# A change to a kernel

A Trainium2 kernel in Tile. Each change is traced through the code before it is run; then its result is given, and at the end why.

## The inputs

From the reference program:

~~~python
D_MODEL = 1024
BATCH = 1
SEQ = 256
DEPTH = 2
N_MEM = 256
RMS_EPS = 1e-6
N_SUBNORMS = 6
ML_HEADS = 4
ML_QK_DIM = D_MODEL // 2 // ML_HEADS
ML_V_DIM = D_MODEL // ML_HEADS
ML_CHUNK = 64
ML_GATE_CAP = 15.0
ML_IN_WIDTH = 2 * ML_HEADS * ML_QK_DIM + 2 * D_MODEL + 2 * ML_HEADS
SB_HEADS = 16
SB_HEAD_DIM = D_MODEL // SB_HEADS
SB_BLOCK = 128
XA_HEADS = 4
XA_HEAD_DIM = D_MODEL // XA_HEADS
D_FF = -(-8 * D_MODEL // (3 * 256)) * 256
N_ML_LAYERS = (DEPTH + 1) // 2
N_SB_LAYERS = DEPTH // 2
DEPTH_2 = 1
CHUNK = 64
Q_BLOCK = 128
EPS = 1e-6
HG_HEADS = 4
HG_DK = 128
HG_DV = 128
HG_WIDTH = HG_HEADS * HG_DK
FOX_HEADS = 8
FOX_DH = 64
FOX_WIDTH = FOX_HEADS * FOX_DH
MEM_HEADS = 4
MEM_DH = 128
MEM_WIDTH = MEM_HEADS * MEM_DH
N_BRANCH = 3
D_FF_2 = 2816
CONV_W = 3
IN_SPLITS = (HG_WIDTH, HG_WIDTH, HG_WIDTH, HG_WIDTH,
             FOX_WIDTH, FOX_WIDTH, FOX_WIDTH, FOX_HEADS,
             MEM_WIDTH, N_BRANCH * D_MODEL)
_drawn_inputs = setup_inputs
def setup_inputs(seed=0):
    out = dict(first_inputs(seed))
    for name, value in second_inputs(seed + 1).items():
        if name != "x":
            out[name + "_2"] = value
    return out
def setup_inputs(seed=0):
    import zlib
    import numpy as np
    out = dict(_drawn_inputs(seed))
    spreads = {}
    factors = {'ml_head_gain': 2.983,
     'mem_2': 2.677,
     'norm_mix_g_2': 8.0,
     'norm_mem_g_2': 8.0,
     'hgrn_lb_logits_2': 8.0,
     'hgrn_norm_g_2': 8.0,
     'fox_f_bias_2': 8.0,
     'fox_q_norm_g_2': 8.0,
     'fox_k_norm_g_2': 8.0,
     'mem_q_norm_g_2': 8.0,
     'mem_k_norm_g_2': 8.0,
     'norm_ffn_g_2': 8.0,
     'ffn_conv_b_2': 27.442}
    for name, (base, spread) in spreads.items():
        noise = np.random.default_rng([zlib.crc32(name.encode()), seed]).standard_normal(out[name].shape)
        drawn = base * np.exp(spread * noise) if base else spread * noise
        out[name] = __import__('jax').numpy.asarray(drawn.astype(out[name].dtype))
    for name, factor in factors.items():
        out[name] = (out[name] * factor).astype(out[name].dtype)
    return out
~~~

## The kernel

This version passes the check below. Parts that the changes do not touch are left out, as marked.

~~~python
from collections import deque
import concourse.bass as bass
from concourse import mybir
from concourse.masks import make_identity
F32 = mybir.dt.float32
F32R = mybir.dt.float32r
BF16 = mybir.dt.bfloat16
U8 = mybir.dt.uint8
AF = mybir.ActivationFunctionType
ALU = mybir.AluOpType
AX = mybir.AxisListType
P = 128
D = 1024
FF = 2816
NEG = -1.0e30
TINY = 2.0 ** -63
EPS = 1e-6
EXP_LN = "natural_log_exp_and_others"
MM = 0.2135
class Slot:
    def __init__(self, v=None):
        self.v = v
class Halves:
    def __init__(self, n, apply=False):
        self.s = [[Slot() for _ in range(n)] for _ in range(2)]
        self.r = [Slot(), Slot()]
        self.apply = apply
        self.tiles = {}
    def __getitem__(self, h):
        return self.s[h]
    def tile(self, net, b):
        if b not in self.tiles:
            self.tiles[b] = [net.t2([P, 2, 2 * P], F32R) for _ in range(2)]
        return self.tiles[b]
    def deliver(self, h, b):
        self.s[h][b].v = [t[:, :, h * P : h * P + P] for t in self.tiles[b]]
class Net:
    LEAD = 9.0
    LEAD_DMA = 16.0
    WARM = 5, 3, 2
    def __init__(self, tc, ins, out, ctx, stop=99):
        self.tc, self.nc, self.ins, self.out, self.stop = tc, tc.nc, ins, out, stop
        pool = lambda **k: ctx.enter_context(tc.tile_pool(**k))
        self.wraw = pool(name="wraw", bufs=5)
        self.whl = pool(name="whl", bufs=10)
        self.act = pool(name="act", bufs=37)
        self.cst = pool(name="cst", bufs=1)
        self.gns = pool(name="gns", bufs=2)
        self.sml = pool(name="sml", bufs=24)
        self.hst = pool(name="hst", bufs=3)
        self.psm = pool(name="psm", bufs=4, space=bass.MemoryType.PSUM)
        self.pst = pool(name="pst", bufs=4, space=bass.MemoryType.PSUM)
        self.n = 0
        self.now = 0.0
        self.main = 0.0
        self.inside = False
        self.side = []
        self.steps = []
        self.wplan = []
        self.plan = 0.0
    def pe(self, us, main=False):
        self.now += us
        if main:
            self.main += us
            self.feed()
            self.poll()
    def spawn(self, gen):
        self.n += 1
        self.side.append((self.now, self.n, gen))
        self.poll()
    def resume(self, k):
        t, n, gen = self.side.pop(k)
        self.now = max(self.now, t)
        self.inside = True
        try:
            d = next(gen)
            self.side.append((self.now + d, n, gen))
        except StopIteration:
            pass
        self.inside = False
    def poll(self):
        if self.inside:
            return
        while True:
            due = [(t, n, k) for k, (t, n, _) in enumerate(self.side) if t <= self.now]
            if not due:
                return
            self.resume(min(due)[2])
    def get(self, slot):
        while isinstance(slot, Slot):
            while slot.v is None:
                assert self.side, "nothing left that could deliver"
                self.resume(min((t, n, k) for k, (t, n, _) in enumerate(self.side))[2])
            slot = slot.v
        return slot
    @staticmethod
    def until(*slots):
        while any(s.v is None for s in slots):
            yield 0.4
    def feed(self):
        while self.loads and self.loads[0][0] - self.main < self.LEAD_DMA:
            self.feed_load()
        while self.splits and self.splits[0][0] - self.main < self.LEAD:
            self.feed_split()
    def feed_load(self):
        p = self.loads.popleft()[1]
        p["raw"] = self.load(*p["spec"])
    def feed_split(self):
        p = self.splits.popleft()[1]
        p["hl"] += self.split_weight(p["raw"])
    def step(self, us, fn):
        self.steps.append(fn)
        self.plan += us
    def weight(self, ap, r0, nk, c0, ncol, us=None):
        c = dict(hl=[], nk=nk)
        st = 2 if ncol > 256 else 4
        for k in range(0, nk, st):
            p = dict(spec=(ap, r0 + k * P, min(st, nk - k), c0, ncol), hl=c["hl"])
            self.wplan.append((self.plan + k * (us or 3 * MM * ncol / 512), p))
        return c
    def go(self):
        self.loads, self.splits = deque(self.wplan), deque(self.wplan)
        self.start()
        for fn in self.steps:
            fn()
        while self.side:
            self.resume(min((t, n, k) for k, (t, n, _) in enumerate(self.side))[2])
    def ahead(self):
        return self.tc.high_priority(offset=60)
    def name(self, s):
        self.n += 1
        return f"{s}{self.n}"
    def t2(self, shape=(P, 512), dt=F32):
        return self.act.tile(list(shape), dt, tag="t2", name=self.name("t"))
    def const(self, shape, dt, s):
        return self.cst.tile(list(shape), dt, tag=s, name=s)
    def small(self, n, dt=F32):
        return self.sml.tile([P, n], dt, tag="s", name=self.name("s"))
    def acc(self):
        return self.psm.tile([P, 512], F32, tag="mm", name=self.name("mm"))
    def bank(self):
        return self.pst.tile([P, 512], F32, tag="tr", name=self.name("tr"))
    def load(self, ap, r0, nk, c0, ncol):
        raw = self.wraw.tile([P, nk, ncol], F32, tag="raw", name=self.name("raw"))
        self.nc.sync.dma_start(
            out=raw, in_=ap[r0 : r0 + nk * P, c0 : c0 + ncol].rearrange("(k p) c -> p k c", p=P)
        )
        return raw
    def split_weight(self, raw):
        hi = self.whl.tile(list(raw.shape), F32R, tag="hi", name=self.name("hi"))
        lo = self.whl.tile(list(raw.shape), F32R, tag="lo", name=self.name("lo"))
        self.nc.scalar.copy(hi, raw)
        self.nc.vector.tensor_sub(lo, raw, hi.bitcast(F32))
        return [(hi[:, j, :], lo[:, j, :]) for j in range(raw.shape[1])]
    def fetch(self, out, ap, late=False):
        d = self.nc.sync.dma_start(out=out, in_=ap)
        if late:
            self.tc.keep_in_program_order(d)
    def gain(self, row, late=False):
        g = self.gns.tile([P, D], F32, tag="g", name=self.name("g"))
        self.fetch(g, row.partition_broadcast(P), late)
        return g
    def prod(self, out, xs, chunk, first, last, k0=0):
        nc = self.nc
        us = MM * out.shape[1] / 512
        hl = chunk["hl"]
        nk = chunk["nk"]
        g = self.get(xs[0])[0].shape[1]
        for j in range(0, nk, 2):
            ks = range(j, min(j + 2, nk))
            for k in ks:
                wh, wl = hl[k]
                a = self.get(xs[(k0 + k) // g])[0][:, (k0 + k) % g, :]
                nc.tensor.matmul(out, lhsT=a, rhs=wh, start=first and k == 0, stop=False)
                nc.tensor.matmul(out, lhsT=a, rhs=wl, start=False, stop=False)
            for k in ks:
                b = self.get(xs[(k0 + k) // g])[1][:, (k0 + k) % g, :]
                nc.tensor.matmul(out, lhsT=b, rhs=hl[k][0], start=False, stop=last and k == nk - 1)
                self.pe(3 * us, True)
    def project(self, xT, ap, blocks, use, kt=8, skew=True, bank=None, mixed=False):
        ks = range(0, kt, 4)
        blocks = [b if isinstance(b, tuple) else (b, 512) for b in blocks]
        acc = {}
        def one(h, i, c, k0):
            width = blocks[i][1]
            def run():
                if k0 == 0:
                    acc[h, i] = (bank or self.acc)()
                ps = acc[h, i]
                self.prod(ps[:, :width], xT[h], c, k0 == 0, k0 + 4 >= kt, k0)
                if k0 + 4 >= kt:
                    use(h, i, ps, *([self.get(xT.r[h])] if isinstance(xT, Halves) else []))
            self.step(3 * MM * c["nk"] * width / 512, run)
        ws = {}
        order = [(h, i) for h in range(2) for i in range(len(blocks))]
        if not skew:
            order = [(h, i) for i in range(len(blocks)) for h in range(2)]
        for h, i in order:
            if i not in ws:
                t = self.plan
                ws[i] = []
                for k0 in ks:
                    ws[i].append(self.weight(ap, k0 * P, min(4, kt - k0), *blocks[i]))
                    self.plan += 3 * MM * min(4, kt - k0) * blocks[i][1] / 512
                self.plan = t
            if not (mixed and i == 0):
                for c, k0 in zip(ws[i], ks):
                    one(h, i, c, k0)
            elif h == 0:
                for c, k0 in zip(ws[i], ks):
                    for j in range(2):
                        one(j, i, c, k0)
    def project_T(self, xT, ap, blocks, use, kt=8, bank=None):
        us = 1.5 * MM
        def one(i, j, ws):
            def run():
                ps = (bank or self.acc)()
                for c in range(2):
                    out, cs = ps[:, c * 256 : c * 256 + 256], slice((2 * j + c) * P, (2 * j + c + 1) * P)
                    for k in range(kt):
                        wh, wl = [w[:, cs] for w in ws[k // 4]["hl"][k % 4]]
                        for h in range(2):
                            self.get(xT[h][k // 2])
                        xh, xl = [t[:, k % 2, :] for t in xT.tiles[k // 2]]
                        self.nc.tensor.matmul(out, lhsT=wh, rhs=xh, start=k == 0, stop=False)
                        self.nc.tensor.matmul(out, lhsT=wh, rhs=xl, start=False, stop=False)
                        self.nc.tensor.matmul(out, lhsT=wl, rhs=xh, start=False, stop=k == kt - 1)
                        self.pe(us, True)
                use(i, j, ps)
            self.step(2 * kt * us, run)
        for i, (c0, width) in enumerate(blocks):
            t = self.plan
            ws = []
            for k0 in range(0, kt, 4):
                ws.append(self.weight(ap, k0 * P, min(4, kt - k0), c0, width, us))
                self.plan += us * 4
            self.plan = t
            for j in range(width // 256):
                one(i, j, ws)
    def do(self, fn):
        self.step(0.0, fn)
    def transpose4(self, src, n=4):
        ps = self.bank()
        for i in range(n):
            self.nc.tensor.transpose(ps[:, i * P : (i + 1) * P], src(i), self.ident)
            self.pe(0.107)
        return ps
    def split(self, ps, n=4, scale=None):
        nc = self.nc
        hi, lo = self.t2([P, n, P], F32R), self.t2([P, n, P], F32R)
        v = ps[:, : n * P].rearrange("p (k t) -> p k t", k=n)
        if scale is None:
            nc.scalar.copy(hi, v)
            nc.vector.tensor_sub(lo, v, hi.bitcast(F32))
        else:
            nc.scalar.activation(hi, v, AF.Copy, scale=scale)
            nc.vector.scalar_tensor_tensor(lo, v, scale, hi.bitcast(F32), ALU.mult, ALU.subtract)
        return hi, lo
    def tsplit(self, t, n=4):
        return self.split(self.transpose4(lambda i: t[:, i * P : (i + 1) * P], n), n)
    def to_T(self, t, scale=None):
        nc = self.nc
        n = t.shape[1] // P
        tp = self.transpose4(lambda j: t[:, j * P : (j + 1) * P], n)
        r = self.t2([P, n, P])
        v = tp[:, : n * P].rearrange("p (k t) -> p k t", k=n)
        if scale is None:
            nc.vector.tensor_copy(r, v)
        else:
            nc.vector.tensor_scalar(r, v, scale, None, ALU.mult)
        return r
    def mmf(self, out, lhsT, rhs, start, stop, **kw):
        self.nc.tensor.matmul(out, lhsT=lhsT, rhs=rhs, start=start, stop=stop, **kw)
        self.pe(rhs.shape[-1] / 600.0)
    def rstd(self, a, b=None):
        nc = self.nc
        n = a.shape[1]
        e, r = self.small(n), self.small(n)
        if b is None:
            nc.gpsimd.tensor_scalar(e, a, EPS, None, ALU.add)
        else:
            nc.gpsimd.tensor_scalar(e, a, EPS, b, ALU.add, ALU.add)
        nc.gpsimd.tensor_tensor(r, e, self.mhalf[:, :n], ALU.pow)
        return r
    def square(self, x, scale, acc):
        junk = self.jnk.tile([P, 512], BF16, tag="junk", name=self.name("junk"))
        self.nc.scalar.activation(junk[:, : x.shape[1]], x, AF.Square, scale=scale, accum_out=acc)
    @staticmethod
    def cols2(x):
        return [x[:, b * 512 : b * 512 + 512] for b in range(2)]
    def norm_T(self, x, g, out, h, late=False):
        nc = self.nc
        def factor():
            ms = self.small(2)
            for b in range(2):
                self.square(x[b], 1.0 / 32.0, ms[:, b : b + 1])
            return self.rstd(ms[:, 0:1], ms[:, 1:2])
        xs = x
        if not late:
            f = factor()
            out.r[h].v = 1.0 if out.apply else f
        if out.apply:
            xs = [self.t2(), self.t2()]
            for b in range(2):
                nc.vector.tensor_scalar(xs[b], x[b], f, None, ALU.mult)
            yield 3.6
        for b in range(2):
            ps = self.transpose4(lambda i: xs[b][:, i * P : (i + 1) * P])
            if late and b == 0:
                yield 0.0
            with self.ahead():
                self.fill(ps, out, h, 2 * b, self.gcols[:, g + 4 * b : g + 4 * b + 4])
            yield 0.3
        if late:
            out.r[h].v = factor()
    def fill(self, ps, out, h, b0=0, gain=None):
        nc = self.nc
        v = [self.v4(ps)[:, 2 * c : 2 * c + 2, :] for c in range(2)]
        hl = [[t[:, :, h * P : h * P + P] for t in out.tile(self, b0 + c)] for c in range(2)]
# ... lines 320 to 355 left out
    def g_norm(l, i):
        return (l * 6 + i) * 8
    def gain_cols(self, loads, c0):
        n = sum(v.shape[0] for v in loads)
        rows = self.t2([n, P])
        i = 0
        for v in loads:
            self.nc.sync.dma_start(out=rows[i : i + v.shape[0], :], in_=v)
            i += v.shape[0]
        yield 8.0
        ps = self.bank()
        self.nc.tensor.transpose(ps[:, :n], rows, self.ident[:n, :n])
        self.pe(0.107)
        self.nc.vector.tensor_copy(self.gcols[:, c0 : c0 + n], ps[:, :n])
    def select(self, view, pattern, base, cm, op, fill=0.0):
        self.nc.gpsimd.affine_select(
            out=view, in_=view, pattern=pattern, compare_op=op, fill=fill, base=base, channel_multiplier=cm
        )
    def constants(self):
        nc = self.nc
        self.mhalf = self.const([P, 16], F32, "mhalf")
        nc.vector.memset(self.mhalf, -0.5)
        self.ident = self.const([P, P], F32, "ident")
        make_identity(nc, self.ident)
# ... lines 380 to 388 left out
        def lower(name, op, v):
            f = self.t2([P, P])
            nc.gpsimd.memset(f, v)
            if op is not None:
                self.select(f, [[-1, P]], 0, 1, op)
            r = self.const([P, P], F32R, name)
            nc.vector.tensor_copy(r, f)
            return r
# ... lines 397 to 399 left out
        def mask(name, pattern, base, cm, op):
            f = self.t2([P, P])
            nc.gpsimd.memset(f, 0.0)
            self.select(f, pattern, base, cm, op, NEG)
            r = self.const([P, 4, P], BF16, name)
            for i in range(4):
                nc.vector.tensor_copy(r[:, i, :], f)
            return r
# ... lines 408 to 410 left out
    def addmask(self, ps, m, **kw):
        self.nc.tensor.matmul(ps, lhsT=self.identb, rhs=m, start=False, stop=True, **kw)
    def table(self, name):
        self.tc.keep_in_program_order(self.nc.scalar.preload_act_table_set(name))
    def v4(self, t):
        return t.rearrange("p (k t) -> p k t", k=4)
    def out_norm(self, x, g_post, g_next, w, y, nxt, kt=8):
        gs = {}
        def gains():
            gs["p"], gs["n"] = self.gain(g_post), g_next
        self.do(gains)
        slots = {h: [Slot(), Slot()] for h in range(2)}
        def use(h, i, ps):
            slots[h][i].v = ps
            if i == 0:
                self.spawn(self.chain_norm(x[h], slots[h], gs, nxt, h))
        self.project(y, w, [0, 512], use, kt=kt)
    def chain_norm(self, x, banks, gs, out, h):
        yield from self.residual(x, banks, gs["p"])
        yield from self.norm_T(self.cols2(x), gs["n"], out, h)
    def mlstm(self, xT, y):
        nc, ins = self.nc, self.ins
        w = ins["ml_w_in"][0]
        S = lambda: [Slot(), Slot()]
# ... lines 435 to 437 left out
        def pre():
            g["bias"] = self.const([P, 8], F32, "mlb")
            self.fetch(g["bias"], ins["ml_b_gate"][0].partition_broadcast(P), True)
            g["gain"] = self.gain(ins["ml_head_gain"][0], True)
        def qk(h, i, ps, r):
            self.spawn(chain_qk(h, i, ps, r))
        def chain_qk(h, i, ps, r):
            t = self.t2()
            nc.scalar.mul(t, ps, r)
            yield 2.0
            (qT, kT)[i][h].v = self.to_T(t)
        def gates(h, i, ps, r):
            gg, t = self.small(8), self.small(8)
            nc.vector.scalar_tensor_tensor(gg, ps[:, 256:264], r, g["bias"], ALU.mult, ALU.add)
            nc.scalar.activation(t, gg, AF.Tanh, scale=1.0 / 15.0)
            th[h].v = t
            if h == 1:
                self.spawn(self.mlstm_decay(th, dec))
        def v(h, i, ps, r):
            t = self.t2()
            nc.scalar.mul(t, ps, r)
            vv[h][i].v = t
        blocks = [(2816, 264), (2048, 512), (2560, 256)]
        def o(h, i, ps, r, i0=1):
            i += i0
            if i == 0:
                gates(h, i, ps, r)
            c, w = blocks[i][0] - 2048, min(blocks[i][1], 512 - blocks[i][0] % 512)
            if i < 2:
                og[h][1 - i].v = self.t2()
            t = og[h][c // 512].v[:, c % 512 : c % 512 + w]
            nc.scalar.activation(t, ps[:, :w], AF.Sigmoid, scale=r)
            nc.vector.tensor_mul(t, t, g["gain"][:, c : c + w])
            if i == 2:
                self.spawn(self.mlstm_out(h, dec, qT, kT, vv, og, y))
        self.project(xT, w, [0], qk, skew=False, mixed=True)
        self.do(pre)
        self.project(xT, w, [512], lambda h, i, ps, r: qk(h, 1, ps, r), skew=False)
        self.project(xT, w, blocks[:1], lambda *a: o(*a, i0=0), skew=False)
        memT = self.memnorm(ins["mem"], self.G_MEM, True)
        self.project(xT, w, [1024, 1536], v, skew=False)
        self.project(xT, w, blocks[1:], o, skew=False)
        return memT
    def mlstm_decay(self, th, dec):
# ... lines 482 to 573 left out
        def run():
            for m in range(2):
                self.spawn(chain(m))
        def chain(m):
            x = [self.t2(), self.t2()]
            for b in range(2):
                self.fetch(x[b], mem[0, m * P : (m + 1) * P, b * 512 : b * 512 + 512], late)
            yield 8.0
            yield from self.norm_T(x, gain, res, m)
        self.do(run)
        return res
    def mem_kT(self, memT, ap, c0, nblk):
        res = [Slot() for _ in range(2 * nblk)]
        def use(i, j, ps):
            t = self.t2([P, 2, 256])
            self.nc.scalar.copy(t, ps.rearrange("p (k t) -> p k t", k=2))
            res[2 * i + j].v = t
        self.project_T(memT, ap, [(c0 + b * 512, 512) for b in range(nblk)], use)
        return res
    def mem_v(self, memT, ap, c0, nblk):
        res = [[Slot() for _ in range(nblk)] for _ in range(2)]
        def use(m, i, ps, r):
            t = self.t2()
            self.nc.scalar.mul(t, ps, r)
            res[m][i].v = t
        self.project(memT, ap, [c0 + b * 512 for b in range(nblk)], use, skew=False)
        return res
    def softmax2(self, ps):
# ... lines 602 to 619 left out
    def xattn(self, xT, l, kT, v, y):
        nc = self.nc
        def use(h, b, ps, r):
            self.spawn(chain(h, b, ps, r))
        def chain(h, b, ps, r):
# ... lines 625 to 647 left out
            y[h][b].v = self.split(o)
        self.project(xT, self.ins["xa_w_q"][l], [0, 512], use)
    BLOCKS = [(0, 512), (2560, 256)] + [(i * 512, 512) for i in range(1, 5)]
    def ffn(self, xT, ap_gu, ap_dn, unit, unit_T, done):
# ... lines 652 to 655 left out
        def gu(i):
            c0, w = self.BLOCKS[i]
            gate = {}
            def use(h, j, ps, r):
                self.spawn(unit(h, j, ps, r, c0, w, us[h, 0], us[h, j]))
            def use_T(j, q, ps):
                if j == 0:
                    gate[q] = unit_T(0, ps, c0 + q * 256, None, None)
                else:
                    unit_T(1, ps, c0 + q * 256, gate[q], u[i].tile(self, q))
                    for h in range(2):
                        u[i].deliver(h, q)
            if i == 0:
                self.project(xT, ap_gu, [(c0, w), (FF + c0, w)], use, bank=self.bank)
            else:
                self.project_T(xT, ap_gu, [(c0, w), (FF + c0, w)], use_T, bank=self.bank)
# ... lines 672 to 680 left out
            def run(n):
                def f():
                    if i == 0 and n == 0:
                        down[h] = [self.acc(), self.acc()]
                    self.prod(down[h][n], u[i][h], down[i, n], i == 0, i == nb - 1)
                    if i == nb - 1:
                        done(h, n, down[h])
                return f
# ... lines 689 to 698 left out
    def split_T(self, v, tiles):
        self.nc.scalar.copy(tiles[0], v)
        self.nc.vector.tensor_sub(tiles[1], v, tiles[0].bitcast(F32))
    def swiglu_T(self, j, ps, c0, s, tiles):
        v = ps.rearrange("p (k t) -> p k t", k=2)
        if j == 0:
            s = self.t2([P, 2, 256])
            self.nc.scalar.activation(s, v, AF.Silu)
            return s
        self.nc.vector.tensor_mul(s, v, s)
        self.split_T(s, tiles)
# ... lines 710 to 725 left out
    def swiglu_unit(self, h, j, ps, r, c0, w, prev, out):
        nc = self.nc
        if j == 0:
            s = self.t2()
            nc.scalar.activation(s[:, :w], ps[:, :w], AF.Silu, scale=r)
            out.v = s
            return
        s = prev.v
        nc.vector.scalar_tensor_tensor(s[:, :w], ps[:, :w], r, s[:, :w], ALU.mult, ALU.mult)
        yield 1.9
        out.v = self.tsplit(s, w // P)
    def conv_unit(self, h, j, ps, r, c0, w, prev, out):
# ... lines 738 to 744 left out
        if j == 0:
            s, u = self.t2([P, n, P]), self.t2([P, n, P])
            nc.scalar.copy(s, tv)
            if h == 0:
                self.hist[c0] = self.hst.tile([P, n, 2], F32, tag="hist", name=self.name("hist"))
# ... lines 750 to 767 left out
        hi, lo = self.t2([P, n, P], F32R), self.t2([P, n, P], F32R)
# ... lines 769 to 771 left out
    def sb_attn(self, xT, y):
# ... lines 773 to 790 left out
        def softplus(ps):
            a, e = self.t2(), self.t2()
            nc.scalar.activation(a, ps, AF.Abs)
            nc.scalar.activation(e, a, AF.Exp, scale=-1.0)
            nc.scalar.activation(a, e, AF.Ln, bias=1.0)
            nc.vector.scalar_tensor_tensor(e, ps, 0.0, a, ALU.max, ALU.add)
            sh, sl = self.t2([P, 512], F32R), self.t2([P, 512], F32R)
            nc.vector.tensor_copy(sh, e)
            nc.vector.tensor_sub(sl, e, sh.bitcast(F32))
            return sh, sl
        def suffix(ps, lhs, sp, stop):
            for i in range(2):
                nc.tensor.matmul(
                    ps, lhsT=lhs, rhs=sp[i], start=False, stop=stop and i == 1, skip_group_check=True
                )
                self.pe(MM)
        def weights(ps):
            t = self.t2()
            nc.scalar.activation(t, ps, AF.Exp)
            return t
# ... lines 811 to 842 left out
        def use_v(h, i, ps, r):
            t = self.t2()
            nc.scalar.mul(t, ps, r)
            sl["v", i, h].v = t
        def use_qk(g):
            def f(i, j, ps):
                t = self.t2([P, 2, 256])
                nc.scalar.activation(
                    t, ps.rearrange("p (k t) -> p k t", k=2), AF.Copy, scale=0.125 if i == 0 else 1.0
                )
                sl["qk"[i], g, j].v = t
                if (i, j) == (1, 1):
                    for h in range(2):
                        self.spawn(attend(g, h))
            return f
        self.do(lambda: self.table(EXP_LN))
        self.project(xT, w, [2048, 2560], use_v)
        for g in range(2):
            self.project_T(xT, w, [(g * 512, 512), (1024 + g * 512, 512)], use_qk(g))
    def rows_const(self):
        nc = self.nc
        ps = self.bank()
        nc.tensor.transpose(ps[:, :P], self.rows, self.ident)
        nc.vector.tensor_copy(self.cols, ps[:, :100])
        nc.vector.scalar_tensor_tensor(
            self.foxg[:, 0:1], self.cols[:, 88:89], 0.125, self.cols[:, 89:90], ALU.mult, ALU.mult
        )
        nc.vector.scalar_tensor_tensor(
            self.foxg[:, 1:2], self.cols[:, 90:91], float(P) ** -0.5, self.cols[:, 91:92], ALU.mult, ALU.mult
        )
    def hgrn_consts(self):
        nc, ins = self.nc, self.ins
        tiles = [self.const([P, 4, P], F32R, "lv0"), self.const([P, 3, P], F32R, "lv1")]
# ... lines 876 to 913 left out
    def hgrn_levels(self, h, sl):
        nc = self.nc
        yield from self.until(sl["hq", 0], sl["hq", 1], sl["hk", h], sl["hlf", h])
        kT, (gh, gl) = sl["hk", h].v, sl["hlf", h].v
        kT = [kT[:, i, :] for i in range(4)]
        qT = [sl["hq", i // 2].v[:, i % 2, h * P : h * P + P] for i in range(4)]
        acc = self.t2([P, 4, P])
        ps = self.bank()
        for i in range(4):
            self.mmf(ps[:, i * P : (i + 1) * P], kT[i], qT[i], True, True)
        nc.vector.tensor_mul(acc, self.v4(ps), self.ident.unsqueeze(1).to_broadcast([P, 4, P]))
        cross = self.t2([P, 4, P])
        for grp, pair in [(a, b) for a in range(2) for b in range(2)]:
            qs, ks = [], []
            nl = 4 if grp == 0 else 3
            for i in (2 * pair, 2 * pair + 1):
                ps = self.bank()
                c = slice(i * P, (i + 1) * P)
                parts = [(ps[:, : nl * P], self.lv[grp])]
                if grp == 1:
                    parts.append((ps[:, 3 * P :], self.lsr if h == 0 else self.upr))
                for o, m in parts:
                    for j, g in enumerate((gh, gl)):
                        nc.tensor.matmul(o, lhsT=g[:, c], rhs=m, start=j == 0, stop=j == 1, skip_group_check=True)
                        self.pe(MM * o.shape[1] / 512)
                e = self.t2([P, 4, P])
                nc.scalar.activation(e, self.v4(ps), AF.Exp)
                qe, ke = self.t2([P, nl, P // 2]), self.t2([P, nl, P])
                for l in range(nl):
                    b = 1 << (4 * grp + l)
                    right = lambda x: x.rearrange("p (n z b) -> p n z b", z=2, b=b)[:, :, 1, :]
                    nc.vector.tensor_mul(
                        qe[:, l, :].rearrange("p (n b) -> p n b", b=b), right(e[:, l, :]), right(qT[i])
                    )
                nc.gpsimd.tensor_mul(ke, e[:, :nl, :], kT[i].unsqueeze(1).to_broadcast([P, nl, P]))
                if grp == 1:
                    nc.vector.tensor_mul(cross[:, i, :], e[:, 3, :], (kT if h == 0 else qT)[i])
                qs.append(qe)
                ks.append(ke)
                yield 1.2
            yield 3.0
            ps = self.bank()
            v = ps.rearrange("p (l k t) -> p l k t", l=4, k=2)
            for l in range(nl):
                for i in range(2):
                    self.mmf(v[:, l, i, :], ks[i][:, l, :], qs[i][:, l, :], True, True)
            for l in range(nl):
                b = 1 << (4 * grp + l)
                blocks = lambda x: x.rearrange("p k (n b) -> p k n b", b=b)
                nc.vector.copy_predicated(
                    acc[:, 2 * pair : 2 * pair + 2, :].rearrange("p k (n z b) -> p k n z b", z=2, b=b)[:, :, :, 1, :],
                    blocks(self.lvm[:, 4 * grp + l, :].unsqueeze(1).to_broadcast([P, 2, P // 2])), blocks(v[:, l]),
                )
            yield 0.5
        sl["ha", h].v, sl["hx", h].v = acc, cross
    def hgrn_out(self, h, sl, y):
        nc = self.nc
        yield from self.until(sl["ha", h], sl["hx", 0], sl["hi", h], sl["hg", h])
        blocks = [(h, sl["ha", h].v)]
        if h == 1:
            ps = self.bank()
            for i in range(4):
                self.mmf(ps[:, i * P : (i + 1) * P], sl["hx", 0].v[:, i, :], sl["hx", 1].v[:, i, :], True, True)
            a = self.t2([P, 4, P])
            nc.scalar.copy(a, self.v4(ps))
            blocks.append((0, a))
        yield 4.0
        o = self.bank()
        for i in range(4):
            c = slice(i * P, (i + 1) * P)
            for j, (s, a) in enumerate(blocks):
                self.mmf(o[:, c], a[:, i, :], sl["hi", s].v[:, c], j == 0, j == len(blocks) - 1)
        ms = self.small(4)
        for i in range(4):
            self.square(o[:, i * P : (i + 1) * P], float(P) ** -0.5, ms[:, i : i + 1])
        r = self.rstd(ms)
        t = self.t2()
        for i in range(4):
            c = slice(i * P, (i + 1) * P)
            nc.vector.scalar_tensor_tensor(
                t[:, c], o[:, c], r[:, i : i + 1], sl["hg", h].v[:, c], ALU.mult, ALU.mult
            )
        yield 4.5
        self.fill(self.transpose4(lambda i: t[:, i * P : (i + 1) * P]), y, h)
# ... lines 998 to 1012 left out
    def chain_head(self, ps, r, nh, slot, scale=None):
        t = self.headnorm(ps, r, nh)
        yield 8.5
        slot.v = self.to_T(t, None if scale is None else self.foxg[:, scale : scale + 1])
    def fox_gate(self, ps, r):
        nc = self.nc
        z, a, e, sp = [self.small(8) for _ in range(4)]
        nc.vector.scalar_tensor_tensor(z, ps, r, self.fox_bias, ALU.mult, ALU.add)
        nc.vector.scalar_tensor_tensor(a, z, -1.0, z, ALU.mult, ALU.min)
        nc.scalar.activation(e, a, AF.Exp)
        nc.scalar.activation(e, e, AF.Ln, bias=1.0)
        nc.vector.tensor_scalar(a, z, -1.0, 0.0, ALU.mult, ALU.max)
        nc.vector.tensor_add(sp, a, e)
        return sp
    def fox_rows(self, sp, slot):
        nc = self.nc
        yield 3.5
        ps = self.bank()
        mm = nc.tensor.matmul
        mm(ps[:8, 0:128], lhsT=sp[0], rhs=self.up, start=True, stop=True)
        mm(ps[:8, 128:256], lhsT=sp[1], rhs=self.up, start=True, stop=False)
        mm(ps[:8, 128:256], lhsT=sp[0], rhs=self.onesf, start=False, stop=True)
        fh, fl = self.t2([8, 256], F32R), self.t2([8, 256], F32R)
        nc.vector.tensor_copy(fh, ps[:8, :256])
        nc.vector.tensor_sub(fl, ps[:8, :256], fh.bitcast(F32))
        slot.v = (fh, fl)
    def fox(self, h, sl, y):
# ... lines 1040 to 1044 left out
        o = self.psm.tile([P, 512], F32, tag="mm", name=self.name("o"))
# ... lines 1046 to 1055 left out
                        v[:, i, :], lhsT=self.id8[:, hd : hd + 1].to_broadcast([8, P]), rhs=f[:, : n * P],
                        start=j == 0, stop=False, **kw,
                    )
                    self.pe(MM * n / 4)
                for s in range(n):
                    self.mmf(
                        v[:, i, s * P : s * P + P], sl["fq", h].v[r, hd // 2, :], sl["fk", s].v[r, hd // 2, :],
                        False, s < h, **kw,
                    )
                nc.tensor.matmul(
                    v[:, i, h * P :], lhsT=self.identb, rhs=self.m_nat[:, 0, :], start=False, stop=True, **kw
                )
            nc.vector.tensor_reduce(mx[:, heads[0] : heads[-1] + 1 : 2], v, axis=AX.X, op=ALU.max, negate=True)
            p = self.t2([P, per, n * P])
            for i, hd in enumerate(heads):
                nc.scalar.activation(
                    p[:, i, :], v[:, i, :], AF.Exp, bias=mx[:, hd : hd + 1], accum_out=sm[:, hd : hd + 1]
                )
            return heads, p
        def values(heads, p):
            tp = self.transpose4(lambda j: p[:, j // n, j % n * P : j % n * P + P])
            pT = self.t2([P, per, n, P])
            nc.vector.tensor_copy(pT, tp.rearrange("p (k s t) -> p k s t", k=per, s=n))
            yield 1.4
            for i, hd in enumerate(heads):
                for s in range(n):
                    self.mmf(
                        o[:, hd * 64 : hd * 64 + 64], pT[:, i, s, :], sl["fv", s].v[:, hd * 64 : hd * 64 + 64],
                        s == 0, s == n - 1,
                    )
        prev = None
        for q in range(8 // per):
            cur = scores(q)
            yield 1.5
            if prev is not None:
                yield from values(*prev)
            prev = cur
        yield 1.0
        yield from values(*prev)
        nc.vector.reciprocal(rc, sm)
        t = self.t2()
        nc.vector.tensor_mul(
            t.rearrange("p (k t) -> p k t", k=8), o.rearrange("p (k t) -> p k t", k=8),
            rc.unsqueeze(2).to_broadcast([P, 8, 64]),
        )
        yield 1.0
        self.fill(self.transpose4(lambda i: t[:, i * P : (i + 1) * P]), y, h)
    def mem_attn(self, h, sl, mk, mv, y):
        yield from self.until(sl["mq", h, 0], sl["mq", h, 1], *mk, mv[0][0], mv[1][0])
        o = self.psm.tile([P, 512], F32, tag="mm", name=self.name("o"))
        for q in range(2):
            sc = self.bank()
            for i in range(2):
                for m in range(2):
                    self.mmf(
                        sc[:, i * 256 + m * P : i * 256 + m * P + P], sl["mq", h, q].v[:, i, :],
                        mk[m].v[:, 2 * q + i, :], True, True,
                    )
            pT = yield from self.softmax2(sc)
            for i in range(2):
                hd = 2 * q + i
                for m in range(2):
                    self.mmf(
                        o[:, hd * P : hd * P + P], mv[m][0].v[:, hd * P : hd * P + P], pT[:, 2 * i + m, :],
                        m == 0, m == 1,
                    )
        self.fill(o, y, h)
    def second_loads(self):
        nc, ins = self.nc, self.ins
        self.onesf = self.const([P, P], F32, "onesf")
        nc.gpsimd.memset(self.onesf, 1.0)
        self.id8 = self.const([8, 8], F32R, "id8")
        nc.vector.tensor_copy(self.id8, self.ident[:8, :8])
        self.cols = self.const([P, 100], F32, "cols")
        self.foxg = self.const([P, 2], F32, "foxg")
        self.fox_bias = self.const([P, 8], F32, "foxb")
        self.hng = self.const([P, P], F32, "hng")
        self.rows = self.t2([P, P])
        nc.vector.memset(self.rows, 0.0)
        load = nc.sync.dma_start
        load(out=self.rows[92:100, :], in_=ins["hgrn_lb_logits_2"].rearrange("i (k p) -> (i k) p", p=P))
        load(out=self.rows[0:66, :], in_=ins["ffn_conv_w_2"][0].rearrange("j (k p) -> (j k) p", p=P))
        load(out=self.rows[66:88, :], in_=ins["ffn_conv_b_2"][0].rearrange("(k p) -> k p", p=P))
        for i, nm in enumerate(("fox_q_norm_g_2", "fox_k_norm_g_2")):
            for c in range(2):
                load(out=self.rows[88 + i : 89 + i, c * 64 : c * 64 + 64], in_=ins[nm][0:1, :])
        for i, nm in enumerate(("mem_q_norm_g_2", "mem_k_norm_g_2")):
            load(out=self.rows[90 + i : 91 + i, :], in_=ins[nm][0:1, :])
        load(out=self.fox_bias, in_=ins["fox_f_bias_2"][0].partition_broadcast(P))
        load(out=self.hng, in_=ins["hgrn_norm_g_2"][0].partition_broadcast(P))
    def second_consts(self):
        nc = self.nc
        self.rows_const()
        lb = self.lower_bound()
        yield 6.0
        self.lb, self.lb1 = self.t2(), self.t2()
        for l, t in zip(lb, (self.lb, self.lb1)):
            nc.scalar.copy(t, self.transpose4(lambda i: l[:, i : i + 1].to_broadcast([P, P])))
            yield 0.5
        self.hgrn_consts()
    def second_memory(self, memT):
        ins = self.ins
        w = ins["mem_kv_w_2"][0]
        mk = [Slot(), Slot()]
        def use(m, i, ps, r):
            self.spawn(self.chain_head(ps, r, 4, mk[m]))
        self.project(memT, w, [0], use)
        return mk, self.mem_v(memT, w, 512, 1)
    def second(self, x, xT, mk, mv, nxt):
        nc, ins = self.nc, self.ins
        w = ins["w_in_2"][0]
        names = ("hq", "hk", "hlf", "hi", "hg", "ha", "hx", "fq", "fk", "fv")
        sl = {(k, h): Slot() for k in names for h in range(2)}
        sl.update({("mq", h, i): Slot() for h in range(2) for i in range(2)})
        sl["fr"] = Slot()
        ya, yb, yc = (Halves(2) for _ in range(3))
        gates, merged, fsp = {}, {}, {}
        def chain_f(h, ps, r):
            s, f, k = [self.t2() for _ in range(3)]
            nc.scalar.activation(s, ps, AF.Sigmoid, scale=r)
            nc.vector.tensor_mul(f, s, self.lb1)
            nc.vector.tensor_add(f, f, self.lb)
            nc.vector.tensor_scalar(k, f, -1.0, 1.0, ALU.mult, ALU.add)
            nc.vector.tensor_scalar(f, f, TINY, None, ALU.max)
            sl["f", h] = f
            yield 5.8
            sl["hk", h].v = self.to_T(k)
        def use_a(h, i, ps, r):
            if i == 0:
                self.spawn(chain_f(h, ps, r))
            else:
                t = self.t2()
                nc.scalar.mul(t, ps, r)
                sl["hi", h].v = t
        def use_b(h, i, ps, r):
            t = self.sigmoid_gate(ps, r)
            nc.gpsimd.tensor_mul(self.v4(t), self.v4(t), self.hng.unsqueeze(1).to_broadcast([P, 4, P]))
            sl["hg", h].v = t
        def use_q(i, j, ps):
            t = self.sigmoid_gate(ps, 1.0)
            sl["hq", j].v = t.rearrange("p (k t) -> p k t", k=2)
            if j == 1:
                self.table(EXP_LN)
                for j in range(2):
                    lf, gh, gl = self.t2(), self.t2([P, 512], F32R), self.t2([P, 512], F32R)
                    nc.scalar.activation(lf, sl["f", j], AF.Ln)
                    nc.vector.tensor_copy(gh, lf)
                    nc.vector.tensor_sub(gl, lf, gh.bitcast(F32))
                    sl["hlf", j].v = (gh, gl)
                self.spawn(self.mixers(sl, ya, yb))
        self.project(xT, w, [512, 1024], use_a)
        self.project(xT, w, [1536], use_b)
        self.project_T(xT, w, [(0, 512)], use_q)
        def use_c(h, i, ps, r):
            if i == 2:
                t = self.t2()
                nc.scalar.mul(t, ps, r)
                sl["fv", h].v = t
            else:
                self.spawn(self.chain_head(ps, r, 8, sl[("fq", "fk")[i], h], 0 if i == 0 else None))
        def use_d(h, i, ps, r):
            if i == 0:
                fsp[h] = self.fox_gate(ps[:, :8], r)
                if h == 1:
                    self.spawn(self.fox_rows(fsp, sl["fr"]))
                ps = ps[:, 8:]
            self.spawn(self.chain_head(ps[:, :256], r, 2, sl["mq", h, i], 1))
        def use_g(n):
            def f(i, j, ps):
                t = self.t2()
                nc.scalar.activation(t, ps, AF.Tanh, scale=0.5)
                gates[n, i, j] = t
            return f
        def use_m(n):
            def f(i, j, ps):
                t = gates[n, i, j]
                nc.vector.scalar_tensor_tensor(t, t, 1.0, ps, ALU.add, ALU.mult)
                if n == 2:
                    merged[i, j] = t
                    return
                m = merged[i, j]
                (nc.gpsimd if n == 0 else nc.vector).tensor_add(m, m, t)
                if n == 1:
                    b = 2 * i + j
                    hi, lo = mT.tile(self, b)
                    m = m.rearrange("p (k t) -> p k t", k=2)
                    nc.scalar.activation(hi, m, AF.Copy, scale=0.5)
                    nc.vector.scalar_tensor_tensor(lo, m, 0.5, hi.bitcast(F32), ALU.mult, ALU.subtract)
                    for h in range(2):
                        mT.deliver(h, b)
            return f
        mT = Halves(4)
        for h in range(2):
            mT.r[h].v = 1.0
        def gate(n):
            self.project_T(xT, w, [(4104 + n * D, 512), (4104 + n * D + 512, 512)], use_g(n))
        def branch(n, nm, yy):
            self.project_T(yy, ins[nm][0], [(0, 512), (512, 512)], use_m(n), kt=4)
        self.project(xT, w, [(3584, 264), (3848, 256)], use_d, skew=False)
        self.do(lambda: [self.spawn(self.mem_attn(h, sl, mk, mv, yc)) for h in range(2)])
        gate(2)
        branch(2, "w_br_mem_2", yc)
        self.project(xT, w, [2048, 2560, 3072], use_c, skew=False)
        gate(0)
        branch(0, "w_br_hgrn_2", ya)
        gate(1)
        branch(1, "w_br_fox_2", yb)
        def use_o(h, i, ps, r):
            c = slice(i * 512, i * 512 + 512)
            nc.vector.tensor_add(x[h][:, c], x[h][:, c], ps)
            if i == 1:
                self.spawn(self.norm_T(self.cols2(x[h]), self.G_FFN, nxt, h))
        self.project(mT, ins["w_out_2"][0], [0, 512], use_o, mixed=True)
    def mixers(self, sl, ya, yb):
        yield 1.5
        for h in range(2):
            yield from self.hgrn_levels(h, sl)
            yield from self.hgrn_out(h, sl, ya)
        for h in range(2):
            yield from self.fox(h, sl, yb)
    def sigmoid_gate(self, ps, r):
        t = self.t2()
        self.nc.scalar.activation(t, ps, AF.Sigmoid, scale=r)
        self.nc.vector.scalar_tensor_tensor(t, ps, r, t, ALU.mult, ALU.mult)
        return t
    def warm_up(self, n, z=None):
        nc = self.nc
        if z is None:
            z = self.t2([P, 512], BF16)
            nc.vector.memset(z, 0.0)
        ps = self.bank()
        for _ in range(n):
            nc.tensor.matmul(ps, lhsT=z[:, :P], rhs=z, start=True, stop=True)
        return z
    def start(self):
        nc, ins, x = self.nc, self.ins, self.x
        engines = mybir.EngineType
        load = lambda h, b: nc.sync.dma_start(
            out=self.cols2(x[h])[b], in_=ins["x"][0, h * P : (h + 1) * P, b * 512 : b * 512 + 512]
        )
        rows = lambda ap: ap.rearrange("(k p) -> k p", p=P)
        self.gcols = self.const([P, P], F32, "gcols")
        self.LEAD = self.LEAD_DMA = -100.0
        with self.tc.manual_schedule(engines={engines.Activation, engines.DVE, engines.PE}):
            z = self.warm_up(self.WARM[0])
            load(0, 0)
            gains = self.gain_cols([ins["norm_gains"].rearrange("l i (k p) -> (l i k) p", p=P)], 0)
            next(gains)
            self.feed_load()
            load(1, 0)
            self.feed_load()
            load(0, 1)
            self.feed_load()
            self.feed_load()
            load(1, 1)
            self.constants()
            nc.scalar.copy(self.small(16), self.mhalf)
            norms = [self.norm_T(self.cols2(x[h]), self.g_norm(0, 0), self.xT, h, True) for h in range(2)]
            next(norms[0])
            next(gains, None)
            next(norms[0])
            self.warm_up(self.WARM[1], z)
            self.feed_split()
            self.feed_split()
            next(norms[1])
            next(norms[1])
            self.warm_up(self.WARM[2], z)
            self.steps.pop(1)()
            self.feed_split()
            next(norms[0])
            self.steps.pop(1)()
            self.feed_split()
            next(norms[1])
            for n in norms:
                next(n, None)
        del self.LEAD, self.LEAD_DMA
        names = ("norm_mix_g_2", "norm_mem_g_2", "norm_ffn_g_2")
        self.spawn(
            self.gain_cols([rows(ins["mem_norm_gain"])] + [rows(ins[nm][0]) for nm in names], self.G_MEM)
        )
    def finish(self, x):
        def run():
            for h in range(2):
                self.nc.sync.dma_start(out=self.out[0, h * P : (h + 1) * P, :], in_=x[h])
        while self.side:
            self.resume(min((t, n, k) for k, (t, n, _) in enumerate(self.side))[2])
        run()
    def run(self, ctx):
        nc, ins, tc = self.nc, self.ins, self.tc
        self.jnk = ctx.enter_context(tc.tile_pool(name="jnk", bufs=2))
        ng = ins["norm_gains"]
        self.hist = {}
        pair = lambda: {h: [Slot(), Slot()] for h in range(2)}
        x = [self.const([P, D], F32, f"x{h}") for h in range(2)]
        xT = Halves(4)
        self.x, self.xT = x, xT
        self.do(self.constants2)
        stop = self.stop
        for l in range(2):
            y, nxt = pair(), Halves(4)
            if l == 0:
                memT = self.mlstm(xT, y)
                wo = ins["ml_w_out"][0]
            else:
                self.sb_attn(xT, y)
                wo = ins["sb_w_out"][0]
            kT = self.mem_kT(memT, ins["xa_w_kv"][l], 0, 2)
            v = self.mem_v(memT, ins["xa_w_kv"][l], 1024, 2)
            self.out_norm(x, ng[l, 1], self.g_norm(l, 2), wo, y, nxt)
            if stop == 3 * l + 1:
                break
            xT, y, nxt = nxt, pair(), Halves(4, True)
            if l == 1:
                self.do(self.second_loads)
                memT = self.memnorm(ins["mem_2"], self.G_MEM2)
            self.xattn(xT, l, kT, v, y)
            if l == 1:
                self.do(lambda: self.spawn(self.second_consts()))
                mk, mv = self.second_memory(memT)
            self.out_norm(x, ng[l, 3], self.g_norm(l, 4), ins["xa_w_o"][l], y, nxt)
            if stop == 3 * l + 2:
                break
            xT, nxt = nxt, Halves(4, True)
            self.ffn_norm(x, l, xT, nxt)
            if stop == 3 * l + 3:
                break
            xT = nxt
        if stop > 6:
            nxt = Halves(4, True)
            self.second(x, xT, mk, mv, nxt)
            if stop > 7:
                self.ffn(nxt, ins["ffn_w_up_2"][0], ins["ffn_w_down_2"][0], self.conv_unit, self.conv_T, self.last(x))
        self.go()
        if stop < 8:
            self.finish(x)
    def ffn_norm(self, x, l, xT, nxt):
        ng, gs = self.ins["norm_gains"], {}
        slots = {h: [Slot(), Slot()] for h in range(2)}
        def gains():
            gs["p"] = self.gain(ng[l, 5])
            gs["n"] = self.g_norm(1, 0) if l == 0 else self.G_MIX
        def done(h, n, banks):
            slots[h][n].v = banks[n]
            if n == 0:
                self.spawn(self.chain_norm(x[h], slots[h], gs, nxt, h))
        self.do(gains)
        self.ffn(xT, self.ins["ffn_w_gate_up"][l], self.ins["ffn_w_down"][l], self.swiglu_unit, self.swiglu_T, done)
    def last(self, x):
        nc = self.nc
        def done(h, n, banks):
            for b in range(2):
                c = slice(n * 512 + b * 256, n * 512 + b * 256 + 256)
                nc.vector.tensor_add(x[h][:, c], x[h][:, c], banks[n][:, b * 256 : b * 256 + 256])
                nc.sync.dma_start(out=self.out[0, h * P : (h + 1) * P, c], in_=x[h][:, c])
        return done
def build(tc, ins, out, stop=99):
    from contextlib import ExitStack
    with ExitStack() as ctx:
        Net(tc, ins, out, ctx, stop).run(ctx)
_INS = [
    "x", "mem", "mem_norm_gain", "norm_gains", "ml_w_in", "ml_b_gate", "ml_head_gain", "ml_w_out", "sb_w_qkv",
    "sb_w_out", "xa_w_q", "xa_w_kv", "xa_w_o", "ffn_w_gate_up", "ffn_w_down", "mem_2", "norm_mix_g_2",
    "norm_mem_g_2", "w_in_2", "hgrn_lb_logits_2", "hgrn_norm_g_2", "fox_f_bias_2", "fox_q_norm_g_2",
    "fox_k_norm_g_2", "mem_kv_w_2", "mem_q_norm_g_2", "mem_k_norm_g_2", "w_br_hgrn_2", "w_br_fox_2",
    "w_br_mem_2", "w_out_2", "norm_ffn_g_2", "ffn_w_up_2", "ffn_conv_w_2", "ffn_conv_b_2", "ffn_w_down_2",
]
def kernel(**inputs):
    import numpy as np
    import concourse.bacc as bacc
    import concourse.tile as tile
    from concourse.bass_utils import run_bass_kernel_spmd
    nc = bacc.Bacc("TRN2", target_bir_lowering=False, num_devices=1)
    arrays, aps = {}, {}
    for name in _INS:
        a = np.ascontiguousarray(inputs[name])
        arrays[f"in_{name}"] = a
        aps[name] = nc.dram_tensor(f"in_{name}", a.shape, mybir.dt.from_np(a.dtype), kind="ExternalInput").ap()
    out = nc.dram_tensor("out_x", (1, 256, D), F32, kind="ExternalOutput").ap()
    with tile.TileContext(nc) as tc:
        build(tc, aps, out)
    r = run_bass_kernel_spmd(nc, [arrays], core_ids=[0])
    return r.results[0]["out_x"]
~~~

## The check

Each version is built for the chip and then run in the instruction-level simulator with its race detector on. The run must end, and the outputs must be finite and agree with the reference within bounds. A version can fail by a data race, a semaphore race, a deadlock, NaN or inf, wrong values, a read of memory that it has not written, or a refusal by the build. The simulator fills memory that was never written with NaN and refuses most reads of bytes that still belong to an earlier tile. Tile gives a tile its slot at its first write; tiles of one tag take their slots in the order in which the code first writes them, while other ready work may be reordered; a deadlock over slots is found when the kernel is built. The race detector takes semaphore waits and drains, with what follows from them, as order. Queue order serves between TensorE's matmuls and transposes, except in the row-tile case below; on another engine it does not order a compute instruction's write after an earlier compute instruction's read, whatever the distance. It also counts as data races, when nothing orders them, two engines on one PSUM bank and 32-partition quadrant, reads included; two matmuls from different row tiles of one tiling mode into one bank and quadrant; and two Pool instructions in which different Q7 cores both read or both write the same 16 partitions, the cores being counted from each operand's start partition. A wait on an engine's compute instruction covers its earlier compute instructions. Most reads of SBUF or PSUM bytes last written under another tensor's name are refused, padding included.

## Change 1, to the kernel above

~~~diff
--- before.py
+++ after.py
@@ -48,8 +48,8 @@
         self.gns = pool(name="gns", bufs=2)
         self.sml = pool(name="sml", bufs=24)
         self.hst = pool(name="hst", bufs=3)
-        self.psm = pool(name="psm", bufs=4, space=bass.MemoryType.PSUM)
-        self.pst = pool(name="pst", bufs=4, space=bass.MemoryType.PSUM)
+        self.psm = pool(name="psm", bufs=3, space=bass.MemoryType.PSUM)
+        self.pst = pool(name="pst", bufs=5, space=bass.MemoryType.PSUM)
         self.n = 0
         self.now = 0.0
         self.main = 0.0
@@ -1267,7 +1267,6 @@
                 self.spawn(self.norm_T(self.cols2(x[h]), self.G_FFN, nxt, h))
         self.project(mT, ins["w_out_2"][0], [0, 512], use_o, mixed=True)
     def mixers(self, sl, ya, yb):
-        yield 1.5
         for h in range(2):
             yield from self.hgrn_levels(h, sl)
             yield from self.hgrn_out(h, sl, ya)
~~~

### Trace

1. Hunks, in order.
 - Hunk 1, `Net.__init__`: `psm` goes from 4 to 3 slots (tag "mm": `acc()`, and `o` in `fox` and `mem_attn`). `pst` goes from 4 to 5 (tag "tr": `bank()`). Each tile is `[P, 512]` F32, 2 KiB per partition, one bank.
 - Hunk 2, `mixers`: `yield 1.5` before the first `hgrn_levels` goes. It touches only the moment at which tracing resumes; no tile or index changes.

2. Space in PSUM. Before, 4 + 4 = 8 banks; after, 3 + 5 = 8. The Trainium skill's PSUM page gives 8 banks of 2 KiB per partition, so the pools still fit.

3. Does removing the yield let `mixers` read an unset slot? `use_q` with j == 1 sets `sl["hq", 1].v`, then both `sl["hlf", j].v`, and only then calls `self.spawn(self.mixers(sl, ya, yb))`. `spawn` polls, and the generator may start at once. Its first line is `yield from self.until(sl["hq", 0], sl["hq", 1], sl["hk", h], sl["hlf", h])`. `hk` comes from `chain_f`, possibly later, and `until` yields 0.4 until it is set. Tiles are read only after that, and Tile derives the waits from the accesses. The hunk shifts trace order by 1.5 units at most; that line closes the question.

4. "tr" with five slots: each new bank waits for an older tile than before, so this loosens the tag. No writer or reader changes.

5. "mm" with three slots: who holds several at once? `project` with `out_norm` runs (0,0), (0,1), (1,0), (1,1). `chain_norm` for h = 0 consumes tiles 1 and 2, each as it is delivered. Tile 4 needs tile 1's slot, and tile 1's readers depend on tile 1 alone, together with earlier values. Three slots do not by themselves block that sequence, since h = 0 can finish without tile 4.

6. `mem_attn`: two generators are spawned, each with its own `o`, while `project_T` takes an `acc()` for gate(2). That is two held plus one moving. The `o` tiles end at `self.fill(o, y, h)`, and their inputs come through `sc = self.bank()`, tag "tr". The moving accumulator is drained by `use_g` straight into a `t2`. No fourth tile is needed to release one of these.

7. The feed-forward. The printed lines are `if i == 0 and n == 0: down[h] = [self.acc(), self.acc()]`, then `self.prod(down[h][n], u[i][h], down[i, n], i == 0, i == nb - 1)`, and `done` only at `i == nb - 1`. Each h owns two accumulators, n = 0 and 1, each open from block 0 to block 5 (`BLOCKS` has six entries). The gate/up products use `bank=self.bank`, so they are not in "mm". The question is whether h = 0 and h = 1 are open together; the ordering lines are partly left out.

8. The weight key settles it: `down[i, n]` carries no h, so one split copy serves both halves. `w_down` has 2816 / 128 = 22 row tiles and two column halves of 512. `weight` uses `st = 2` at ncol 512, so there are 11 hi tiles per half and 22 in all. `whl` has 10 slots for "hi". Running all blocks for h = 0 before h = 1 would hold 22 hi tiles through h = 0, which does not fit in 10. The version that passes therefore must use the weights of some blocks for both halves before h = 0 is through its last block, so all four accumulators are open together.

9. Slots by hand, with T1..T4 the four in order of first write. T1, T2, T3 take the three "mm" slots once earlier tiles drain. T4's first write is its block-0 matmul with `start` true, and it needs T1's slot. T1 is released only after its block-5 product and its readers in the residual chain.

10. Can reordering rescue T1? Other ready matmuls may pass T4's blocked write, so T1 to T3 can advance while weights last. T4's block-0 matmuls read two hi tiles (`nk` = 4 at `st` = 2), which stay unreleased. Later hi tiles are first written in code order: the tenth after the held one needs its slot. Between block 0 and block 5 there are the gate/up weights of later blocks, eight chunks of four k tiles over more than ten hi tiles in total, plus the other down weights. So block 5's hi tiles cannot be written before T4's block-0 read, T4 waits for T1, and T1 waits for block 5's weights. The cycle closes, in layer 0's `ffn` already.

11. With four slots T4 had its own bank and the cycle had no edge from T4 to T1. The 5th "tr" slot does not help, being another pool and tag.

12. Weighing: the yield hunk closes by `until`; the bank total closes at 8. The four long-lived accumulators on three slots form a slot cycle on any order of ready work. The forecast is a deadlock over slots, found when the kernel is built.

Verdict before the run: it deadlocks (chance of passing: 4 in 100).

### Result

The version deadlocked.

~~~text
DeadlockException: Deadlock detected!
Tile g1392_6693 (needed by I-6694, InstDMACopy from kernel.py::156) is waiting for a slot of tag 'g' of pool 'gns' (bufs=2); all of that tag's slots are held by g1135_5680, g568_2399.
Tile mm643_2780 (needed by I-2799, InstMatmult from kernel.py::174) is waiting for a slot of tag 'mm' of pool 'psm' (bufs=3); all of that tag's slots are held by mm631_2735, mm632_2736, mm642_2779.
Tile hi773_3722 (needed by I-3724, InstTensorCopy from kernel.py::152) is waiting for a slot of tag 'hi' of pool 'whl' (bufs=10); all of that tag's slots are held by hi619_2651, hi622_2669, hi668_2970, hi708_3276, hi711_3294, hi754_3606, hi757_3624, hi767_3699, hi769_3708, hi771_3713.
Tile raw788_3827 (needed by I-3828, InstDMACopy from kernel.py::145) is waiting for a slot of tag 'raw' of pool 'wraw' (bufs=5); all of that tag's slots are held by raw764_3653, raw775_3733, raw776_3740, raw777_3743, raw778_3750.
If the tiles on a line above must be live at the same time, raise bufs= for their tag or give some of them another tag.
  line 1433, in kernel: with tile.TileContext(nc) as tc:
~~~

## Trying a fix

Step 9 found this: T1 to T3 are mm631, mm632 and mm642, which hold the three slots of 'mm', and T4 is mm643, needed by I-2799. The waits for hi773, raw788 and g1392 queue behind it. The fourth accumulator needs a bank outside 'mm'.

~~~diff
--- before.py
+++ after.py
@@ -682,5 +682,5 @@
                 def f():
                     if i == 0 and n == 0:
-                        down[h] = [self.acc(), self.acc()]
+                        down[h] = [self.acc(), self.bank() if h else self.acc()]
                     self.prod(down[h][n], u[i][h], down[i, n], i == 0, i == nb - 1)
                     if i == nb - 1:
~~~

Both feed-forwards then keep three accumulators in 'mm' and one in 'tr'. Four of the five 'tr' slots still serve gate, up and transposes, as before the change; the total stays at eight banks. The earlier phases of layer 0 got past three slots. The main risk is a later phase, chiefly sb_attn with its left-out lines, that likely needs more of 'mm'. A pass is somewhat more likely than not. Chance of passing: 64 in 100.

The patched version passed the check.

The pass confirms that `self.bank() if h else self.acc()` cures the deadlock over slots; it was not run on a chip. The risk that the forecast guessed from `sb_attn`'s left-out lines did not show. "Both feed-forwards" is wrong: `ffn` is called three times, twice through `ffn_norm` and once with `ffn_w_up_2`, and all use the patched line. While that accumulator is open, the fifth "tr" slot is given up. Removing `yield 1.5` was not tested alone.

## Why change 1 failed

The deciding rule is the message's own: a tile waits while all slots of its tag are held. In `ffn` the two halves keep two accumulators each until `i == nb - 1`, so four banks are open together. Before the change, `bufs=4` for `psm` gave each its own slot.

The wait for hi773 does not only queue behind this one, as the try has it; it closes the cycle. By the key `down[i, n]` both halves read one split copy, so weights that mm643 has not read stay held. Its column half of `w_down` has 7 "hi" tiles in blocks 0 to 3, the gate weights of block 5 need 4 more together, and the tag has 10 slots, so the holders of "mm" wait in turn for weights that get no slot. The message does not say which weights the ten held tiles carry; this part rests on the count.

On a chip. The build stops while the instructions are being ordered, so no program exists and nothing reaches a chip.

The trace in hindsight. The forecast was right, by the cause the message shows; steps 7 to 10 decided it.

Step 9, "it needs T1's slot", and step 5, "Tile 4 needs tile 1's slot", are too narrow: any slot of the tag would serve, and the message lists all three holders.

Step 10, "eight chunks of four k tiles", is miscounted: after block 0 the gate/up weights are 4 chunks for the 256-wide block and 16 for the four 512-wide ones, 20 chunks in 4 + 32 = 36 hi tiles; "more than ten" stands. Its "the tenth after the held one needs its slot" assumes rotation, whereas Tile gives out any free slot; step 4's "waits for an older tile than before" rests on the same assumption.

Step 8 infers the order of halves from left-out lines; the names of the two pairs now support it for block 0. Step 11's "does not help" holds for the change as made; the patched version puts the fourth accumulator in that pool. It does not restore `yield 1.5`, and its pass agrees with step 3.

To carry over. When a change lowers the slots of a PSUM tag, count the accumulators that stay open together in each phase, here two halves times two column banks, and check whether releasing them needs something that the blocked accumulator holds up, here the weight slots that its unread weights keep.
